# One tensor for the high and low halves of the normalised activations, wide high-weight matmuls for one glu and one conv tile, and reuse of SBUF scratch to pay for it

A Trainium2 kernel in raw Bass, reviewed for correctness before it was run.

## The reference

~~~python
import math
import jax, jax.numpy as jnp
from jax import lax
import numpy as np
D_MODEL = 1024
BATCH = 1
SEQ = 256
DEPTH = 2
N_MIXERS = 2
N_POOL_LAYERS = (DEPTH + 1) // 2
N_MOBA_LAYERS = DEPTH // 2
POOL_WINDOWS = (2, 4, 8, 16)
N_POOL_GROUPS = len(POOL_WINDOWS)
POOL_GROUP = D_MODEL // N_POOL_GROUPS
HEAD_DIM = 64
N_HEADS = D_MODEL // HEAD_DIM
MOBA_BLOCK = 256
MOBA_TOPK = 3
Q_CHUNK = 128
NUM_BUCKETS = 32
MAX_DISTANCE = 1024
D_FF = 4 * D_MODEL
EPS = 1e-6
def rmsnorm(x, g):
    xf = x.astype(jnp.float32)
    y = xf * lax.rsqrt(jnp.mean(xf * xf, axis=-1, keepdims=True) + EPS)
    return (y * g.astype(jnp.float32)).astype(x.dtype)
def modulate(h, shift, scale):
    return h * (1 + scale[:, None, :]) + shift[:, None, :]
def t5_bucket(dist):
    max_exact = NUM_BUCKETS // 2
    nf = jnp.maximum(dist, 1).astype(jnp.float32)
    large = max_exact + (jnp.log(nf / max_exact) / math.log(MAX_DISTANCE / max_exact)
                         * (NUM_BUCKETS - max_exact)).astype(jnp.int32)
    large = jnp.minimum(large, NUM_BUCKETS - 1)
    return jnp.where(dist < max_exact, dist, large)
def pool_mixer(h, w_pool, pool_scale):
    B, S, D = h.shape
    hf = h.astype(jnp.float32)
    cs = jnp.concatenate([jnp.zeros((B, 1, D), jnp.float32), jnp.cumsum(hf, axis=1)], axis=1)
    t = jnp.arange(S)
    groups = []
    for g, w in enumerate(POOL_WINDOWS):
        sl = slice(g * POOL_GROUP, (g + 1) * POOL_GROUP)
        cs_g = cs[:, :, sl]
        lo = jnp.maximum(t + 1 - w, 0)
        win_sum = cs_g[:, 1:] - jnp.take(cs_g, lo, axis=1)
        cnt = jnp.minimum(t + 1, w).astype(jnp.float32)[None, :, None]
        groups.append(win_sum / cnt - hf[:, :, sl])
    pooled = jnp.stack(groups, axis=2)
    y = jnp.einsum('bsgi,gio->bsgo', pooled, w_pool.astype(jnp.float32)).reshape(B, S, D)
    return (y * pool_scale.astype(jnp.float32)).astype(h.dtype)
def moba_attention(h, w_qkv, w_o, rel_bias):
    B, S, D = h.shape
    H, Dh, BL = N_HEADS, HEAD_DIM, MOBA_BLOCK
    qkv = h @ w_qkv
    q, k, v = jnp.split(qkv, 3, axis=-1)
    q = q.reshape(B, S, H, Dh).transpose(0, 2, 1, 3)
    k = k.reshape(B, S, H, Dh).transpose(0, 2, 1, 3)
    v = v.reshape(B, S, H, Dh).transpose(0, 2, 1, 3)
    nb = -(-S // BL)
    pad = nb * BL - S
    kb = jnp.pad(k, ((0, 0), (0, 0), (0, pad), (0, 0))).reshape(B, H, nb, BL, Dh)
    vb = jnp.pad(v, ((0, 0), (0, 0), (0, pad), (0, 0))).reshape(B, H, nb, BL, Dh)
    kmean = jnp.mean(kb.astype(jnp.float32), axis=3)
    top = min(MOBA_TOPK, nb - 1)
    scale = HEAD_DIM ** -0.5
    rb = rel_bias.astype(jnp.float32)
    rbT = rb.T
    bi = jnp.arange(B)[:, None, None]
    hi = jnp.arange(H)[None, :, None]
    hi4 = jnp.arange(H)[None, :, None, None]
    n_chunks = S // Q_CHUNK
    def chunk_fn(ci):
        s0 = ci * Q_CHUNK
        qf = lax.dynamic_slice_in_dim(q, s0, Q_CHUNK, axis=2).astype(jnp.float32)
        tq = s0 + jnp.arange(Q_CHUNK)
        own = s0 // BL
        k_own = lax.dynamic_index_in_dim(kb, own, axis=2, keepdims=False)
        v_own = lax.dynamic_index_in_dim(vb, own, axis=2, keepdims=False)
        dist_own = tq[:, None] - (own * BL + jnp.arange(BL))[None, :]
        bias_own = rb[t5_bucket(jnp.maximum(dist_own, 0))].transpose(2, 0, 1)[None]
        logit_own = jnp.einsum('bhqd,bhkd->bhqk', qf, k_own.astype(jnp.float32)) * scale + bias_own
        logit_own = jnp.where((dist_own >= 0)[None, None], logit_own, -jnp.inf)
        logits = []
        sel = []
        if top > 0:
            gate = jnp.einsum('bhqd,bhnd->bhqn', qf, kmean)
            past = jnp.arange(nb) < own
            gate = jnp.where(past[None, None, None], gate, -jnp.inf)
            _, idx = lax.top_k(gate, top)
            for r in range(top):
                idx_r = idx[..., r]
                k_sel = kb[bi, hi, idx_r]
                kpos = idx_r[..., None] * BL + jnp.arange(BL)
                dist = tq[None, None, :, None] - kpos
                bias_r = rbT[hi4, t5_bucket(jnp.maximum(dist, 0))]
                lg = jnp.einsum('bhqd,bhqkd->bhqk', qf, k_sel.astype(jnp.float32)) * scale + bias_r
                lg = jnp.where((idx_r < own)[..., None], lg, -jnp.inf)
                logits.append(lg)
                sel.append(idx_r)
        logits.append(logit_own)
        p = jax.nn.softmax(jnp.concatenate(logits, axis=-1), axis=-1)
        out = jnp.einsum('bhqk,bhkd->bhqd', p[..., top * BL:], v_own.astype(jnp.float32))
        for r in range(top):
            v_sel = vb[bi, hi, sel[r]]
            out = out + jnp.einsum('bhqk,bhqkd->bhqd', p[..., r * BL:(r + 1) * BL],
                                   v_sel.astype(jnp.float32))
        return out.astype(h.dtype)
    o = lax.map(chunk_fn, jnp.arange(n_chunks))
    o = o.transpose(1, 0, 3, 2, 4).reshape(B, S, D)
    return o @ w_o
def squared_relu_mlp(h, w_up, w_down):
    a = jax.nn.relu(h @ w_up)
    return (a * a) @ w_down
def first_inputs(seed: int = 0) -> dict:
    key = jax.random.key(seed)
    ks = jax.random.split(key, 16)
    f32 = jnp.float32
    D = D_MODEL
    nrm = lambda k, shape, s: jax.random.normal(k, shape, f32) * s
    return {
        "x": nrm(ks[0], (BATCH, SEQ, D), 1.0),
        "c": nrm(ks[1], (BATCH, D), 1.0),
        "rel_bias": nrm(ks[2], (NUM_BUCKETS, N_HEADS), 0.5),
        "w_mod": nrm(ks[3], (DEPTH, D, 6 * D), 0.5 * D ** -0.5),
        "b_mod": nrm(ks[4], (DEPTH, 6 * D), 0.02),
        "norm_mix": 1.0 + nrm(ks[5], (DEPTH, D), 0.02),
        "norm_mlp": 1.0 + nrm(ks[6], (DEPTH, D), 0.02),
        "w_pool": nrm(ks[7], (N_POOL_LAYERS, N_POOL_GROUPS, POOL_GROUP, POOL_GROUP), POOL_GROUP ** -0.5),
        "pool_scale": 1.0 + nrm(ks[8], (N_POOL_LAYERS, D), 0.05),
        "w_qkv": nrm(ks[9], (N_MOBA_LAYERS, D, 3 * D), D ** -0.5),
        "w_o": nrm(ks[10], (N_MOBA_LAYERS, D, D), D ** -0.5),
        "w_up": nrm(ks[11], (DEPTH, D, D_FF), D ** -0.5),
        "w_down": nrm(ks[12], (DEPTH, D_FF, D), D_FF ** -0.5),
        "norm_final": 1.0 + nrm(ks[13], (D,), 0.02),
    }
def first_block(x, c, rel_bias, w_mod, b_mod, norm_mix, norm_mlp, w_pool, pool_scale,
              w_qkv, w_o, w_up, w_down, norm_final):
    c_act = jax.nn.silu(c)
    for i in range(DEPTH):
        mod = c_act @ w_mod[i] + b_mod[i]
        sh1, sc1, g1, sh2, sc2, g2 = jnp.split(mod, 6, axis=-1)
        h = modulate(rmsnorm(x, norm_mix[i]), sh1, sc1)
        if i % N_MIXERS == 0:
            y = pool_mixer(h, w_pool[i // N_MIXERS], pool_scale[i // N_MIXERS])
        else:
            y = moba_attention(h, w_qkv[i // N_MIXERS], w_o[i // N_MIXERS], rel_bias)
        x = x + g1[:, None, :] * y
        h = modulate(rmsnorm(x, norm_mlp[i]), sh2, sc2)
        x = x + g2[:, None, :] * squared_relu_mlp(h, w_up[i], w_down[i])
    return rmsnorm(x, norm_final)
DEPTH_2 = 1
D_CONV = 1024
CONV_K = 31
D_RNN = 1280
LRU_HEADS = 16
LRU_BLOCK = D_RNN // LRU_HEADS
LRU_CONV_K = 4
LRU_C = 8.0
D_FF_2 = ((int(math.ceil(8 * D_MODEL / 3)) + 255) // 256) * 256
IN_SPLITS = (2 * D_CONV, D_RNN, D_RNN, D_MODEL, D_MODEL)
D_IN = sum(IN_SPLITS)
def rmsnorm_2(x, g):
    xf = x.astype(jnp.float32)
    y = xf * lax.rsqrt(jnp.mean(xf * xf, axis=-1, keepdims=True) + EPS)
    return (y * g.astype(jnp.float32)).astype(x.dtype)
def layernorm(x, g, b):
    xf = x.astype(jnp.float32)
    mu = jnp.mean(xf, axis=-1, keepdims=True)
    xc = xf - mu
    var = jnp.mean(xc * xc, axis=-1, keepdims=True)
    y = xc * lax.rsqrt(var + EPS) * g.astype(jnp.float32) + b.astype(jnp.float32)
    return y.astype(x.dtype)
def causal_depthwise_conv(u, w, b):
    k, c = w.shape
    u_pad = jnp.pad(u, ((0, 0), (k - 1, 0), (0, 0)))
    y = lax.conv_general_dilated(
        u_pad, w[:, None, :].astype(u.dtype), window_strides=(1,), padding='VALID',
        dimension_numbers=('NWC', 'WIO', 'NWC'), feature_group_count=c)
    return y + b.astype(u.dtype)
def _linear_recurrence_combine(left, right):
    a1, b1 = left
    a2, b2 = right
    return a1 * a2, a2 * b1 + b2
def rg_lru(xb, wa, ba, wx, bx, lam):
    bsz, s, d = xb.shape
    xf = xb.astype(jnp.float32)
    xh = xf.reshape(bsz, s, LRU_HEADS, LRU_BLOCK)
    r = jax.nn.sigmoid(jnp.einsum('bshi,hij->bshj', xh, wa.astype(jnp.float32)).reshape(bsz, s, d)
                       + ba.astype(jnp.float32))
    i = jax.nn.sigmoid(jnp.einsum('bshi,hij->bshj', xh, wx.astype(jnp.float32)).reshape(bsz, s, d)
                       + bx.astype(jnp.float32))
    log_a = -LRU_C * r * jax.nn.softplus(-lam.astype(jnp.float32))
    a = jnp.exp(log_a)
    mult = jnp.sqrt(-jnp.expm1(2.0 * log_a))
    bterm = mult * (i * xf)
    _, h = lax.associative_scan(_linear_recurrence_combine, (a, bterm), axis=1)
    return h.astype(xb.dtype)
def second_inputs(seed: int = 0) -> dict:
    key = jax.random.key(seed)
    ks = jax.random.split(key, 32)
    f32 = jnp.float32
    L = DEPTH_2
    def nrm(k, shape, fan_in, scale=1.0):
        return jax.random.normal(k, shape, f32) * (scale * fan_in ** -0.5)
    def small(k, shape, s=0.02):
        return jax.random.normal(k, shape, f32) * s
    x = jax.random.normal(ks[0], (BATCH, SEQ, D_MODEL), f32)
    a0 = jax.random.uniform(ks[16], (L, D_RNN), f32, 0.9, 0.999)
    lru_lambda = jnp.log(a0) - jnp.log1p(-a0)
    return {
        "x": x,
        "norm1_g": 1.0 + small(ks[1], (L, D_MODEL)),
        "w_in": nrm(ks[2], (L, D_MODEL, D_IN), D_MODEL),
        "b_in": small(ks[3], (L, D_IN)),
        "conv_dw_w": nrm(ks[4], (L, CONV_K, D_CONV), CONV_K),
        "conv_dw_b": small(ks[5], (L, D_CONV)),
        "conv_ln_g": 1.0 + small(ks[6], (L, D_CONV)),
        "conv_ln_b": small(ks[7], (L, D_CONV)),
        "conv_w_out": nrm(ks[8], (L, D_CONV, D_MODEL), D_CONV),
        "conv_b_out": small(ks[9], (L, D_MODEL)),
        "lru_conv_w": nrm(ks[10], (L, LRU_CONV_K, D_RNN), LRU_CONV_K),
        "lru_conv_b": small(ks[11], (L, D_RNN)),
        "lru_wa": nrm(ks[12], (L, LRU_HEADS, LRU_BLOCK, LRU_BLOCK), LRU_BLOCK),
        "lru_ba": small(ks[13], (L, D_RNN)),
        "lru_wx": nrm(ks[14], (L, LRU_HEADS, LRU_BLOCK, LRU_BLOCK), LRU_BLOCK),
        "lru_bx": small(ks[15], (L, D_RNN)),
        "lru_lambda": lru_lambda,
        "lru_w_out": nrm(ks[17], (L, D_RNN, D_MODEL), D_RNN),
        "w_mix_out": nrm(ks[18], (L, D_MODEL, D_MODEL), D_MODEL),
        "norm2_g": 1.0 + small(ks[19], (L, D_MODEL)),
        "ffn_w1": nrm(ks[20], (L, D_MODEL, D_FF_2), D_MODEL),
        "ffn_w3": nrm(ks[21], (L, D_MODEL, D_FF_2), D_MODEL),
        "ffn_w2": nrm(ks[22], (L, D_FF_2, D_MODEL), D_FF_2),
        "norm_f_g": 1.0 + small(ks[23], (D_MODEL,)),
    }
def second_block(x, norm1_g, w_in, b_in, conv_dw_w, conv_dw_b, conv_ln_g, conv_ln_b,
              conv_w_out, conv_b_out, lru_conv_w, lru_conv_b, lru_wa, lru_ba, lru_wx,
              lru_bx, lru_lambda, lru_w_out, w_mix_out, norm2_g, ffn_w1, ffn_w3, ffn_w2,
              norm_f_g):
    split_idx = list(np.cumsum(IN_SPLITS)[:-1])
    for l in range(DEPTH_2):
        h = rmsnorm_2(x, norm1_g[l])
        z = h @ w_in[l] + b_in[l]
        z_glu, z_rx, z_rg, z_ga, z_gb = jnp.split(z, split_idx, axis=-1)
        u = z_glu[..., :D_CONV] * jax.nn.sigmoid(z_glu[..., D_CONV:])
        u = causal_depthwise_conv(u, conv_dw_w[l], conv_dw_b[l])
        u = jax.nn.silu(layernorm(u, conv_ln_g[l], conv_ln_b[l]))
        y_a = u @ conv_w_out[l] + conv_b_out[l]
        xb = causal_depthwise_conv(z_rx, lru_conv_w[l], lru_conv_b[l])
        hb = rg_lru(xb, lru_wa[l], lru_ba[l], lru_wx[l], lru_bx[l], lru_lambda[l])
        y_b = (hb * jax.nn.gelu(z_rg, approximate=True)) @ lru_w_out[l]
        m = jax.nn.sigmoid(z_ga) * y_a + jax.nn.sigmoid(z_gb) * y_b
        x = x + m @ w_mix_out[l]
        h = rmsnorm_2(x, norm2_g[l])
        x = x + (jax.nn.silu(h @ ffn_w1[l]) * (h @ ffn_w3[l])) @ ffn_w2[l]
    return rmsnorm_2(x, norm_f_g)
def setup_inputs(seed=0):
    out = dict(first_inputs(seed))
    for name, value in second_inputs(seed + 1).items():
        if name != "x":
            out[name + "_2"] = value
    return out
def reference(
    x, c, rel_bias, w_mod, b_mod, norm_mix, norm_mlp, w_pool, pool_scale, w_qkv, w_o, w_up,
    w_down, norm_final, norm1_g_2, w_in_2, b_in_2, conv_dw_w_2, conv_dw_b_2, conv_ln_g_2,
    conv_ln_b_2, conv_w_out_2, conv_b_out_2, lru_conv_w_2, lru_conv_b_2, lru_wa_2, lru_ba_2,
    lru_wx_2, lru_bx_2, lru_lambda_2, lru_w_out_2, w_mix_out_2, norm2_g_2, ffn_w1_2, ffn_w3_2,
    ffn_w2_2, norm_f_g_2,
):
    x = first_block(
        x, c, rel_bias, w_mod, b_mod, norm_mix, norm_mlp, w_pool, pool_scale, w_qkv, w_o, w_up,
        w_down, norm_final,
    )
    return second_block(
        x, norm1_g_2, w_in_2, b_in_2, conv_dw_w_2, conv_dw_b_2, conv_ln_g_2, conv_ln_b_2,
        conv_w_out_2, conv_b_out_2, lru_conv_w_2, lru_conv_b_2, lru_wa_2, lru_ba_2, lru_wx_2,
        lru_bx_2, lru_lambda_2, lru_w_out_2, w_mix_out_2, norm2_g_2, ffn_w1_2, ffn_w3_2,
        ffn_w2_2, norm_f_g_2,
    )
_drawn_inputs = setup_inputs
def setup_inputs(seed=0):
    import zlib
    import numpy as np
    out = dict(_drawn_inputs(seed))
    spreads = {}
    factors = {'norm_mix': 7.384,
     'norm_mlp': 3.835,
     'pool_scale': 3.608,
     'norm1_g_2': 4.959,
     'b_in_2': 3.388,
     'conv_dw_b_2': 12.495,
     'conv_ln_g_2': 142.965,
     'conv_ln_b_2': 132.477,
     'conv_b_out_2': 92.867,
     'lru_conv_b_2': 12.586,
     'lru_ba_2': 55.546,
     'lru_bx_2': 46.045,
     'norm2_g_2': 17.816,
     'norm_f_g_2': 23.239}
    for name, (base, spread) in spreads.items():
        noise = np.random.default_rng([zlib.crc32(name.encode()), seed]).standard_normal(out[name].shape)
        drawn = base * np.exp(spread * noise) if base else spread * noise
        out[name] = __import__('jax').numpy.asarray(drawn.astype(out[name].dtype))
    for name, factor in factors.items():
        out[name] = (out[name] * factor).astype(out[name].dtype)
    return out
~~~

## The kernel before

This version passed the check below.

Parts that the change does not touch are left out, as marked.

~~~python
from contextlib import ExitStack, contextmanager
import math
import numpy as np
import concourse.bass as bass
from concourse import mybir
ALU = mybir.AluOpType
ACT = mybir.ActivationFunctionType
AX = mybir.AxisListType
F32 = mybir.dt.float32
F32R = mybir.dt.float32r
P = 128
SEQ = 256
D = 1024
DC = D // P
FFC = 4 * D // P
RC = 1280 // P
F2C = 2816 // P
HEADS, HD = 16, 64
EPS = 1e-6
WINDOWS = (2, 4, 8, 16)
TAPS, RTAPS = 31, 4
UT = 8
PAIR = 2 * UT * P
RAW = 4
HL = 4
LINE, HALF = 128, 16
ROW = 288
HI_LEAD = 4
LO_LEAD = 3
ONCE = {"down0": 3, "down1": 2}
PHASES = [("pool", 2, 8), ("up0", 32, 32), ("down0", 32, 8), ("qkv", 24, 24), ("o", 8, 8),
          ("up1", 32, 32), ("down1", 32, 8), ("glu", 16, 16), ("rx", 10, 10), ("rg", 10, 10),
          ("gates", 8, 20), ("gb", 8, 8), ("ga", 8, 8), ("lru", 10, 8), ("conv", 8, 8),
          ("mix", 8, 8), ("ffn", 44, 44), ("w2", 22, 8)]
GLU_SPLIT = 16
POOL_TAPS = 2
RG_SPLIT = 8
WHOLE = ("rg", "gb", "ga", "lru")
ACT_READS = ("rg", "gates", "gb", "ga")
U0, B0, T0, A0, NATIVE = {}, {}, {}, {}, set()
def _phases():
    units = tiles = by_vector = by_scalar = turned = 0
    for name, u, t in PHASES:
        U0[name], B0[name], T0[name], A0[name] = units, tiles + turned, by_vector, by_scalar
        if name == "glu":
            B0[name], turned = tiles + 2, 2
            NATIVE.update(range(units + GLU_SPLIT, units + u))
        if name in WHOLE:
            NATIVE.update(range(units + (RG_SPLIT if name == "rg" else 0), units + u))
        units, tiles = units + u, tiles + t
        if name == "rg":
# ... lines 52 to 57 left out
N_UNITS = _phases()
N_PAIRS = N_UNITS // 2
# ... lines 60 to 68 left out
MOD_ORDER = (1, 0, 2, 4, 3, 5)
MODS = 48
MOD_FIRST = 20
def second_half(chunks):
    return [(m, k) for m in range(4, 8) for k in range(chunks)]
LRU_TILES, LAST_TILES = second_half(RC), second_half(F2C)
LRU_UNIT, LAST_UNIT = ({m: len(t) // UT + max(n for n, mk in enumerate(t) if mk[0] == m) // UT for m in range(4, 8)}
# ... lines 76 to 78 left out
VEC = {}
# ... lines 80 to 88 left out
NVEC = _columns()
# ... lines 90 to 98 left out
GATES = gate_stream()
GATE_UNITS = 8
LAST_TAPS = (TAPS - 1) * (DC - POOL_TAPS)
REC_AT = (1, 3, 5, 7, 9, 10, 11, 12, 13, 14)
MULT_AT = 3
HB_AT = (6, 7, 8, 9, 10, 11, 12, 13, 14, 15)
TAPS_AT = {"glu": [0, 0, 0, 0, 0, 1, 1, 1] + 8 * [2],
# ... lines 106 to 108 left out
SUM_AT = 9
TAPS_AT["gb"][-1] = LAST_TAPS
GATE_AT = [(n * GATE_UNITS // len(GATES),
            n - sum(t * GATE_UNITS // len(GATES) < n * GATE_UNITS // len(GATES) for t in range(len(GATES))))
           for n in range(len(GATES))]
GATE_DONE = [GATE_AT[n][0] for n, g in enumerate(GATES) if g[4]]
ROWS = 4
SLOTS = 5
BATCHES = [((SC1, SH1, G1), g) for g in range(4)] + [((SC2, SH2), g) for g in range(4)]
HEAD = len(BATCHES)
BATCHES += [(48 + 8 * G1, None), (48 + 8 * SC2, None)]
ROW_COUNT = [ROWS if g is None else len(kinds) for kinds, g in BATCHES]
MOD_AT = {("up0", 20): HEAD, ("up0", 28): HEAD + 1}
COLS_AT = {("up0", 22): HEAD, ("up0", 30): HEAD + 1}
# ... lines 123 to 127 left out
DOTS = [(48 + 8 * SH2, p) for p in range(4)]\
    + [(base, p) for p in range(4) for base in (8 * G2, 48 + 8 * SC1, 48 + 8 * SH1)]\
    + [(48 + 8 * G2, p) for p in range(4)]
DOTS_AT = {("up0", 9 + 3 * d): d for d in range(4)}
DOTS_AT.update({("down0", 8 * p + at): 4 + 3 * p + n for p in range(4) for n, at in enumerate((1, 2, 5))})
DOTS_AT.update({("down1", 8 * p): 16 + p for p in range(4)})
PIECES = [("rows", q) for q in range(MOD_FIRST)] + [("dots", d) for d in range(4)]\
    + [("rows", q) for q in range(MOD_FIRST, MOD_FIRST + 2 * ROWS)] + [("dots", d) for d in range(4, 20)]
ROWS_PIECE = [n for n, (kind, _) in enumerate(PIECES) if kind == "rows"]
DOTS_PIECE = [n for n, (kind, _) in enumerate(PIECES) if kind == "dots"]
PIECES_AFTER = [4, 5, 6, 7, 8, 10, 12, 13, 15, 16, 16, 17, 18, 19, 20, 22, 23, 24, 26, 27, 28, 30, 31, 32, 48, 49, 50, 51]
def pieces_after(p):
    return [MOD_FIRST + n for n, after in enumerate(PIECES_AFTER) if after == p]
def build(nc, weights, w_mod, w_dots, c_row, x_in, vectors, rel_bias, buckets, inv_count, identity, out):
    scratch = nc.dram_tensor("bias_by_distance", [HEADS, 384], F32, kind="Internal").ap()
    with ExitStack() as ctx:
        def sb(name, shape, dt=F32, where=ctx):
            return where.enter_context(nc.sbuf_tensor(name, shape, dt))
        def sem(name):
            return ctx.enter_context(nc.semaphore(name))
        def half_line(name, where=ctx):
            where.enter_context(nc.sbuf_tensor(f"{name}_half_line", [P, HALF], F32, align_bytes=LINE))
        raw = sb("raw", [P, RAW, PAIR])
        w_hi = ctx.enter_context(nc.sbuf_tensor("w_hi", [P, HL, UT * P], F32R, align_bytes=LINE))
        w_lo = sb("w_lo", [P, HL, UT * P], F32R)
        x = sb("x", [P, DC, SEQ])
        half_line("xg_lo")
        xg_lo = sb("xg_lo", [P, DC, ROW], F32R)
        with ExitStack() as part:
            half_line("xg_hi", part)
            xg_hi = sb("xg_hi", [P, DC, ROW], F32R, part)
        sb("behind_xg_hi", [P, DC * ROW + 2 * HALF])
        vec = sb("vec", [P, NVEC])
        modv = sb("modv", [P, 96])
        gain = sb("gain", [P, 4, DC])
        gate0 = sb("gate0", [P, DC])
        gain1 = sb("gain1", [P, DC])
        ones = sb("ones", [P, P])
        ident = sb("ident", [P, P])
        pick = sb("pick", [P, ROWS])
        rstd = sb("rstd", [P, SEQ + 2])
        rstd1 = sb("rstd1", [P, SEQ])
        var = sb("var", [P, SEQ])
        newt = sb("newt", [P, 2, SEQ])
        acc = sb("acc", [P, SEQ])
        acc2 = sb("acc2", [P, SEQ])
        sq = sb("sq", [P, 2, SEQ])
        ab = sb("ab", [P, 2, SEQ + 2])
        sp = sb("sp", [P, 8, RC])
        first = ExitStack()
        cz = sb("cz", [P, DC, 64], F32, first)
        mod_raw = sb("mod_raw", [P, SLOTS, DC * SEQ], F32, first)
        c_all = sb("c_all", [P, D], F32, first)
        mod_row = sb("mod_row", [P, 2, SEQ], F32, first)
        ub = sb("ub", [P, 2, SEQ], F32, first)
        sb2 = sb("sb2", [P, 2, SEQ], F32, first)
        with ExitStack() as part:
            PADW = SEQ + 16
            h_pad = sb("h_pad", [P, DC, PADW], F32, part)
            s2 = sb("s2", [P, DC, PADW], F32, part)
            s4 = sb("s4", [P, 6, PADW], F32, part)
            s8 = sb("s8", [P, 4, PADW], F32, part)
            s16 = sb("s16", [P, 2, PADW], F32, part)
            invc = sb("invc", [P, 4, 16], F32, part)
            rbx = sb("rbx", [33, HEADS], F32, part)
            bkt = sb("bkt", [33, 384], F32, part)
            bydist = sb("bydist", [HEADS, 384], F32, part)
            half_line("pool", part)
            pool_w_hi = sb("pool_w_hi", [P, 2, UT * P], F32R, part)
            pool_w_lo = sb("pool_w_lo", [P, 2, UT * P], F32R, part)
            pool_hi = sb("pool_hi", [P, DC, SEQ], F32R, part)
            pool_lo = sb("pool_lo", [P, DC, SEQ], F32R, part)
        with ExitStack() as part:
            half_line("hid", part)
            hid = sb("hid", [P, 2, FFC, SEQ], F32R, part)
            hid_hi, hid_lo = hid[:, 0], hid[:, 1]
        with ExitStack() as part:
            qT = sb("qT", [P, 2, SEQ], F32, part)
            kT = sb("kT", [P, 2, SEQ], F32, part)
            vT = sb("vT", [P, 2, SEQ], F32, part)
            vtok = sb("vtok", [P, 2, SEQ], F32, part)
            toep = sb("toep", [P, 2, 2, 384], F32, part)
            logit = sb("logit", [P, 2, 384], F32, part)
            prob = sb("prob", [P, 2, 384], F32, part)
            probn = sb("probn", [P, 2, 384], F32, part)
            pT = sb("pT", [P, 2, 384], F32, part)
            smx = sb("smx", [P, 2, 8], F32, part)
            half_line("o", part)
# ... lines 216 to 218 left out
        with ExitStack() as part:
            RXW = SEQ + RTAPS - 1
            UW = SEQ + TAPS - 1
# ... lines 222 to 243 left out
        four = [ctx.enter_context(nc.psum_tensor(f"bank{b}", [P, 512], F32)) for b in range(4)]
        s_banks = ctx.enter_context(nc.psum_tensor("s_banks", [P, 2, 512], F32))
        banks = four + [s_banks[:, e, :] for e in range(2)] + [ctx.enter_context(nc.psum_tensor(f"bank{b}", [P, 512], F32)) for b in (6, 7)]
# ... lines 247 to 325 left out
        y_scaled, yout_done, stored = sem("y_scaled"), sem("yout_done"), sem("stored")
        def col(name, k, n=1):
            return vec[:, VEC[name] + k:VEC[name] + k + n]
        def loop_units(eng, name, step, end=None):
# ... lines 330 to 338 left out
            for v in tail:
                step(v // 8, v % 8)
        def out_bank(name, v):
            if name in ("down0", "down1"):
                return banks[v % 2]
# ... lines 344 to 382 left out
        def _(sp):
# ... lines 384 to 407 left out
            sp.dma_start(rbx[0:32, :], rel_bias).then_inc(small_in, 16)
            sp.dma_start(bkt[:], buckets).then_inc(small_in, 16)
            sp.dma_start(ident[:], identity).then_inc(small_in, 16)
            sp.dma_start(invc[:].rearrange("p g n -> p (g n)"), inv_count).then_inc(inv_in, 16)
# ... lines 412 to 416 left out
            sp.wait_ge(bias_cp, 1)
            sp.dma_start(scratch, bydist[:]).then_inc(bias_out, 16)
            pieces(5)
            pair(2, 2)
# ... lines 421 to 430 left out
            def toeplitz(a):
                if a >= 2:
                    sp.wait_ge(logit_done, a - 1)
                for seg, base in ((slice(0, 128), 128), (slice(128, 384), 0)):
                    src = bass.AP(scratch.tensor, base + 2 * 384 * a,
                                  [[1, P], [384, 2], [1, seg.stop - seg.start]])
                    sp.dma_start(toep[:, a % 2, :, seg], src).then_inc(toep_in[a % 2], 16)
            sp.wait_ge(bias_out, 16)
            p0 = U0["qkv"] // 2
            for n in range(12):
# ... lines 441 to 465 left out
        def _(pool):
            nc.gpsimd.memset(cz[:], 0.0).then_inc(consts, 1)
            nc.gpsimd.memset(ones[:], 1.0).then_inc(consts, 1)
            nc.gpsimd.memset(rstd[:, SEQ:SEQ + 2], 1.0).then_inc(consts, 1)
            pool.wait_ge(consts, 3)
            nc.gpsimd.memset(rbx[32:33, :], -1e30).then_inc(consts, 1)
            pool.wait_ge(consts, 4)
            for t in (h_pad, s2, s4, s8):
                nc.gpsimd.memset(t[:, :, 0:16], 0.0).then_inc(consts, 1)
            pool.wait_ge(pe_units, U0["glu"])
            nc.gpsimd.memset(rx[:, :, 0:RTAPS - 1], 0.0).then_inc(pads, 1)
            nc.gpsimd.memset(u[:, :, 0:TAPS - 1], 0.0).then_inc(pads, 1)
            pool.wait_ge(pads, 2)
            def pool_product(k):
                if k > 2:
                    pool.wait_ge(pool_tap, POOL_TAPS * (k - 2))
                for e in range(POOL_TAPS):
                    m = DC - POOL_TAPS + e
                    nc.gpsimd.tensor_tensor(pool_prod[:, k % 2, e, :], u[:, m, k:k + SEQ],
                                            col("dw_w", DC * k + m).broadcast_to((P, SEQ)), ALU.mult).then_inc(pool_mult, 1)
            def pool_add(k):
                pool.wait_ge(pool_mult, POOL_TAPS * k)
# ... lines 488 to 500 left out
        def _(pe):
            def product(dst, slot, s, r_hi, r_lo, start, stop, w=(w_hi, w_lo)):
                by_high(dst, slot, s, r_hi, r_lo, start, w)
                return by_low(dst, slot, s, r_hi, stop, w)
            def by_high(dst, slot, s, r_hi, r_lo, start, w=(w_hi, w_lo)):
                hi = w[0][:, slot, s * P:(s + 1) * P]
                pe.matmul(dst, hi, r_hi, start=start, stop=False, skip_group_check=True)
                pe.matmul(dst, hi, r_lo, start=False, stop=False, skip_group_check=True)
            def by_high_once(bank, slot, s, both, start):
                pe.matmul(bank.rearrange("p (a n) -> p a n", a=2), w_hi[:, slot, s * P:(s + 1) * P], both, start=start, stop=False,
                          skip_group_check=True)
            def by_low(dst, slot, s, r_hi, stop, w=(w_hi, w_lo)):
                lo = w[1][:, slot, s * P:(s + 1) * P]
                return pe.matmul(dst, lo, r_hi, start=False, stop=stop, skip_group_check=True)
# ... lines 515 to 556 left out
            def pool_group(g):
                unit_ready("pool", 0, g // 2)
                pe.wait_ge(pool_in, g + 1)
                if g:
                    pe.wait_ge(tile_read, 2 * g)
                for m in (2 * g, 2 * g + 1):
                    for kk in range(2):
# ... lines 564 to 584 left out
            pe.wait_ge(small_in, 48)
            pe.matmul(banks[0][0:HEADS, 0:384], rbx[:], bkt[:], start=True, stop=True).then_inc(bias_mm, 1)
            pe.wait_ge(pick_done, 1)
            cols(0)
# ... lines 589 to 622 left out
            def bank_free(name, i, j):
                if name == "qkv":
                    pe.wait_ge(tile_read, T0[name] + 8 * i + j - 2)
                elif name == "up0" and i == 0 and j in (4, 5, 6):
                    pe.wait_ge(*((mod_read, HEAD), (tile_read, T0["up0"]), (mod_copied, HEAD))[j - 4])
                elif name in ("rx", "rg", "conv", "mix") or name == "glu" and 8 * i + j >= 4:
                    pe.wait_ge(*freed(name, 8 * i + j))
                else:
                    pe.wait_ge(tile_read, 8 * i + (T0[name] + j - 3))
            def first_two(name, r_hi, r_lo, n, ready, between=None):
                early_chunks = DC - 2
                for part in (range(0, early_chunks), range(early_chunks, DC)):
                    if part[0] and between is not None:
                        between()
                    for j in range(2):
                        dst, slot = out_bank(name, j), (U0[name] + j) % HL
                        if part[0] == 0:
                            high_ready(name, 0, j)
                            bank_free(name, 0, j)
                        for k in part:
                            if j == 0:
                                pe.wait_ge(ready[0], ready[1] + k + 1)
                            by_high(dst[:, 0:n], slot, k, r_hi[:, k, 0:n], r_lo[:, k, 0:n], k == 0)
                        if part[0] == 0:
                            low_ready(name, 0, j)
                        for k in part:
                            mm = by_low(dst[:, 0:n], slot, k, r_hi[:, k, 0:n], k == DC - 1)
                        if part[-1] == DC - 1:
                            mm.then_inc(pe_units, 1)
            def whole(name, i, j, r_hi, r_lo, n):
                high_ready(name, i, j)
                bank_free(name, i, j)
                dst = out_bank(name, 8 * i + j if name in ("up0", "qkv") else j)
                for k in range(DC):
                    by_high(dst[:, 0:n], (U0[name] + j) % HL, k, r_hi[:, k, 0:n], r_lo[:, k, 0:n], k == 0)
                low_ready(name, i, j)
                for k in range(DC):
                    mm = by_low(dst[:, 0:n], (U0[name] + j) % HL, k, r_hi[:, k, 0:n], k == DC - 1)
                mm.then_inc(pe_units, 1)
            def down(name, i, j):
                high_ready(name, i, j)
                base = 0 if name == "down0" else 32
                dst = out_bank(name, j // 4)
                if j % 4 == 0:
                    pe.wait_ge(tile_read, 2 * i + (T0[name] + j // 4 - (1 if not isinstance(i, int) or i or j else 3)))
                for s in range(UT):
                    k = 8 * (j % 4) + s
                    if j < 4:
                        pe.wait_ge(hid_lo_done, base + k + 1)
                    if isinstance(i, int) and 8 * i + j < ONCE[name]:
                        by_high_once(dst[:, :], (U0[name] + j) % HL, s, hid[:, :, k, :], k == 0)
                    else:
                        by_high(dst[:, 0:SEQ], (U0[name] + j) % HL, s, hid_hi[:, k, :], hid_lo[:, k, :], k == 0)
                low_ready(name, i, j)
                for s in range(UT):
                    k = 8 * (j % 4) + s
# ... lines 679 to 689 left out
            def up_phase(name):
                if name == "up0":
                    pe.wait_ge(tile_read, T0[name])
                pe.wait_ge(shift_done, 4 if name == "up0" else 6)
                def step(i, j):
# ... lines 695 to 749 left out
            def o_part(j, chunks):
                unit_ready("o", 0, j)
                pe.wait_ge(tile_read, T0["o"] + max(0, j - 3))
                for k in chunks:
                    pe.wait_ge(o_lo_done, k + 1)
# ... lines 755 to 835 left out
            def lru(v):
# ... lines 837 to 847 left out
                mm.then_inc(pe_units, 1)
            def halves(name, v, per, r_hi, r_lo, ready):
                h, r = v // per, v % per
                high_ready(name, v // 8, v % 8)
                for s in range(UT):
# ... lines 853 to 855 left out
                    if r == 0 and s < 4:
                        pe.wait_ge(*((tile_read, T0[name] + m - 3) if name == "w2" else freed(name, m)))
                    by_high(out_bank(name, m)[:, 0:SEQ], (U0[name] + v) % HL, s, r_hi[:, k, :], r_lo[:, k, :], k == 0)
                low_ready(name, v // 8, v % 8)
# ... lines 860 to 863 left out
            for v in range(10):
                lru(v)
                if v == 3:
                    pe.wait_ge(stat_in, 2)
                    pe.matmul(stat_bank[:, 0:SEQ], ones[:], acc[:], start=True, stop=False)
                    pe.wait_ge(stat_in, 3)
                    pe.matmul(stat_bank[:, 0:SEQ], ones[:], acc2[:], start=False, stop=True).then_inc(stat_mm, 1)
                if v == 6:
                    stats((stat_in, 4), acc2)
# ... lines 873 to 900 left out
        def _(act):
            def split(name, i, j):
# ... lines 903 to 907 left out
                if not isinstance(i, int):
                    act.wait_ge(pe_units, 8 * i + at - HL + 1)
                elif 8 * i + at >= U0["up0"] + HL:
                    act.wait_ge(pe_units, slot_user(8 * i + at) + 1)
                act.activation(pool_w_hi[:, at, :] if name == "pool" and at < 2 else w_hi[:, at % HL, :], raw[:, slot, (at % 2) * UT * P:(at % 2 + 1) * UT * P],
                               ACT.Copy).then_inc(hi_done, 1)
            def mod_copy(b):
# ... lines 915 to 917 left out
                row_bank = row_banks[b % 2 if b < HEAD else 0]
                act.activation(mod_row[:, b % 2, :], row_bank[:, 0:SEQ], ACT.Copy).then_inc(mod_copied, 1)
            def mod_work(name, v):
                if (name, v) in MOD_AT:
# ... lines 922 to 932 left out
            act.activation(cz[:, :, 31:32], vec[:, VEC["c"]:VEC["c"] + DC].rearrange("p (c a) -> p c a", a=1),
                           ACT.Silu).then_inc(c_act, 1)
            act.activation(sp[:, 0, :], col("lam", 0, RC), ACT.Abs).then_inc(c_act, 1)
            act.wait_ge(c_act, 2)
            act.activation(sp[:, 1, :], sp[:, 0, :], ACT.Exp, scale=-1.0).then_inc(c_act, 1)
# ... lines 938 to 1097 left out
            for v in range(16):
# ... lines 1099 to 1105 left out
                if v % 2 == 1:
# ... lines 1107 to 1111 left out
                    else:
                        act.wait_ge(pe_units, U0["glu"] + v + 1)
                        src = out_bank("glu", v)[:, 0:SEQ]
                    act.activation(sq[:, m % 2, :], src, ACT.Sigmoid, bias=col("b_in", v)).then_inc(z_done, 1)
                elif m >= 1:
                    first_tap(m - 1)
# ... lines 1118 to 1140 left out
            for v in range(GATE_UNITS):
                while g < 20 and GATE_DONE[g] == v:
                    m, which = g // 2, g % 2
                    act.wait_ge(pe_units, U0["gates"] + v + 1)
                    act.activation((rt, ig)[which][:, m, :], out_bank("gates", g)[:, 0:SEQ], ACT.Sigmoid,
                                   bias=col(("ba", "bx")[which], m)).then_inc(act_read, 1)
                    g += 1
                split("gates", 0, v)
# ... lines 1149 to 1164 left out
            def ln_activate(m):
                act.activation(y[:, m, :], y[:, m, :], ACT.Silu, bias=col("ln_b", m), scale=col("ln_g", m)).then_inc(ln_silu, 1)
                act.wait_ge(ln_silu, m + 1)
                act.activation(xg_hi[:, m, 0:SEQ], y[:, m, :], ACT.Copy).then_inc(ln_hi, 1)
            act.wait_ge(ln_c, 1)
            act.activation(u[:, :, 0:SEQ], y[:], ACT.Square).then_inc(ln_sq, 1)
# ... lines 1171 to 1179 left out
            for m in range(8):
                split("conv", 0, m)
                act.wait_ge(m_done, m + 1)
                act.activation(act_hi[:, m, :], sga[:, m, :], ACT.Copy).then_inc(act_hi_done, 1)
            for m in range(8):
                res_square("mix", 4, 0, m, lambda m: col("norm2", m))
                split("mix", 0, m)
            def ffn(i, j):
                if j % 2 == 0:
                    act.wait_ge(tile_read, 8 * i + (T0["ffn"] + j + 1))
                    act.activation(sq[:, (j // 2) % 2, :], ab[:, 0, 0:SEQ], ACT.Silu).then_inc(f_silu, 1)
                split("ffn", i, j)
            for j in range(8):
# ... lines 1193 to 1201 left out
            for v in range(22):
                for m in W2_DONE.get(v, ()):
                    res_square("w2", 5, 0, m, None)
                    act.activation(yout[:, m, :], x[:, m, :], ACT.Copy, scale=col("norm_f", m)).then_inc(y_scaled, 1)
                split("w2", v // 8, v % 8)
            root(9)
        @block.vector
        def _(ve):
# ... lines 1210 to 1214 left out
            def split(name, i, j):
# ... lines 1216 to 1221 left out
                ve.tensor_tensor(lo, raw[:, slot, (at % 2) * UT * P:(at % 2 + 1) * UT * P], hi.bitcast(F32), ALU.subtract).then_inc(lo_done, 1)
            def rsqrt(n, dst, first=True):
                ve.wait_ge(root_done, n)
                link(ve.tensor_tensor(newt[:, 0, :], newt[:, 1, :], newt[:, 1, :], ALU.mult))
# ... lines 1226 to 1303 left out
            W, EDGE = slice(16, 16 + SEQ), slice(16, 32)
# ... lines 1305 to 1320 left out
            def pool_residual(g):
                ve.wait_ge(pool_mm, g + 1)
                for m in (2 * g, 2 * g + 1):
                    ve.scalar_tensor_tensor(x[:, m, :], pool_bank[:, SEQ * (m % 2):SEQ * (m % 2 + 1)], gate0[:, m:m + 1], x[:, m, :],
                                            ALU.mult, ALU.add).then_inc(tile_read, 1)
            def operand(g, b):
                mod_group(b)
# ... lines 1328 to 1348 left out
            ve.wait_ge(bias_mm, 1)
            ve.tensor_copy(bydist[:], banks[0][0:HEADS, 0:384]).then_inc(bias_cp, 1)
            ve.wait_ge(consts, 8)
            ve.wait_ge(inv_in, 16)
# ... lines 1353 to 1375 left out
            def evict(name, i, j):
                ve.wait_ge(pe_units, 8 * i + (U0[name] + j + 1))
                src = out_bank(name, 8 * i + j if name == "up0" else j)
                ve.tensor_tensor(ab[:, j % 2, :], src[:, 0:SEQ + 2], rstd[:], ALU.mult).then_inc(tile_read, 1)
            def hidden(name, i, j):
                base = 0 if name == "up0" else 32
                t = 8 * i + j
                ve.wait_ge(hid_hi_done, 8 * i + (base + j + 1))
                ve.wait_ge(sq2_done, 8 * i + (base + j + 1))
                ve.tensor_tensor(chunk(hid_lo, t), sb2[:, j % 2, :], chunk(hid_hi, t).bitcast(F32),
                                 ALU.subtract).then_inc(hid_lo_done, 1)
                if isinstance(i, int):
                    mod_work(name, t)
            def up(name, i, j):
                evict(name, i, j)
                t = 8 * i + j
                if not isinstance(t, int) or t > (0 if name == "up1" else 7):
                    split(name, i, j)
                elif t in (5, 6):
                    split(name, 0, t + 1)
                hidden(name, i, j)
            def first_units():
                split("pool", 0, 4)
                evict("up0", 0, 0)
                evict("up0", 0, 1)
                split("pool", 0, 5)
                hidden("up0", 0, 0)
                evict("up0", 0, 2)
                split("pool", 0, 6)
                hidden("up0", 0, 1)
                evict("up0", 0, 3)
                hidden("up0", 0, 2)
                split("up0", 0, 5)
                hidden("up0", 0, 3)
            def up_phase(name, n):
                if name == "up1":
                    split(name, 0, 0)
                variance(n, n, stat_bank)
                if name == "up0":
                    split("pool", 0, 3)
                rsqrt(n, rstd[:, 0:SEQ])
                if name == "up0":
                    first_units()
                unrolled = 32 if name == "up0" else 16
                for v in range(4 if name == "up0" else 0, unrolled):
# ... lines 1421 to 1425 left out
            def clear(n, two=False):
                ve.memset(acc[:], 0.0).then_inc(acc_done, 1)
                if two:
                    ve.memset(acc2[:], 0.0).then_inc(acc2_done, 1)
            def residual(name, i, j, gate):
                m = 2 * i + j
                dst, src = chunk(x, m), out_bank(name, j)[:, 0:SEQ]
                if gate is None:
                    ve.tensor_tensor(dst, src, dst, ALU.add).then_inc(tile_read, 1)
                else:
                    g = modv[:, gate + m:gate + m + 1] if isinstance(m, int) else modv[:, bass.ds(m + gate, 1)]
                    if name in ONCE and isinstance(m, int) and m == 0:
                        link(ve.scalar_tensor_tensor(dst, out_bank(name, j)[:, SEQ:2 * SEQ], g, dst, ALU.mult, ALU.add))
                    ve.scalar_tensor_tensor(dst, src, g, dst, ALU.mult, ALU.add).then_inc(tile_read, 1)
            def finish(name, n, i, j, gains):
                m = 2 * i + j
# ... lines 1442 to 1449 left out
                if name == "down1":
                    ve.wait_ge(acc2_done, 2 * i + (j + 1))
                    ve.tensor_tensor(acc2[:], acc2[:], sq[:, 1, :], ALU.add).then_inc(acc2_done, 1)
                ve.tensor_tensor(acc[:], acc[:], sq[:, 0 if name == "down1" else j % 2, :], ALU.add).then_inc(acc_done, 1)
            def down(name, n, i, j, gate, gains):
                mod_work(name, 8 * i + j)
# ... lines 1456 to 1494 left out
            def projected(j, part):
                v = 3 * j + part
                ve.wait_ge(pe_units, U0["qkv"] + v + 1)
                if v >= 2:
                    ve.wait_ge(qkv_done, v - 1)
                ve.tensor_tensor(ab[:, v % 2, :], out_bank("qkv", v)[:, 0:SEQ + 2], rstd[:], ALU.mult).then_inc(tile_read, 1)
                if v:
                    split("qkv", v // 8, v % 8)
# ... lines 1503 to 1518 left out
                if j < DC:
                    projected(j, 2)
            split("o", 0, 0)
            o_low(DC - 1)
            make_gain(3, 48 + 8 * SC2, col("norm_mlp", 8, DC))
            ve.wait_ge(gain_done, HEAD + 5)
            shift(48 + 8 * SH2)
            clear(2)
            for j in range(8):
                ve.wait_ge(pe_units, U0["o"] + j + 1)
                residual("o", 0, j, 48 + 8 * G1)
                if j:
                    split("o", 0, j)
                    finish("o", 2, 0, j - 1, lambda m: gain[:, 3, one(m)])
            finish("o", 2, 0, 7, lambda m: gain[:, 3, one(m)])
            up_phase("up1", 4)
            clear(3, two=True)
            for v in range(32):
                down("down1", 3, v // 8, v % 8, 48 + 8 * G2, lambda m: gain1[:, one(m)])
            def scaled(name, v, w=SEQ):
                ve.wait_ge(pe_units, U0[name] + v + 1)
                ve.tensor_tensor(ab[:, v % 2, 0:SEQ], out_bank(name, v)[:, 0:SEQ], rstd[:, 0:SEQ], ALU.mult).then_inc(tile_read, 1)
            def recurrent_conv(m):
                ve.wait_ge(rtap_done, m + 1)
                t = rec_sum(m)
                for k in (1, 2):
                    link(ve.scalar_tensor_tensor(t, rx[:, m, k:k + SEQ], col("rw", RC * k + m), t, ALU.mult, ALU.add))
                ve.scalar_tensor_tensor(t, rx[:, m, 3:3 + SEQ], col("rw", RC * 3 + m), t, ALU.mult, ALU.add)\
                    .then_inc(xb_done, 1)
            def low(n, m, src, ready):
                ve.wait_ge(*ready)
                ve.wait_ge(act_hi_done, n + 1)
                ve.tensor_tensor(act_lo[:, m, :], src, act_hi[:, m, :].bitcast(F32), ALU.subtract).then_inc(act_lo_done, 1)
            def xb_low(m):
                low(m, m, rec_sum(m), (xb_done, m + 1))
            def taps(n0, n1):
                for n in range(n0, min(n1, LAST_TAPS)):
                    pair, k, m = n // (2 * (TAPS - 1)), n % (2 * (TAPS - 1)) // 2 + 1, n % 2
                    m += 2 * pair
                    if k == 1:
                        ve.wait_ge(ytap_done, 2 * pair + 2)
                    if n > 1:
                        ve.wait_ge(tap_done, n - 1)
# ... lines 1562 to 1569 left out
            for v in range(16):
# ... lines 1571 to 1579 left out
                if v == 8:
                    ve.tensor_copy(var[:], acc2[:]).then_inc(var_done, 1)
                if v == 9:
                    rsqrt(6, rstd1[:])
# ... lines 1584 to 1591 left out
                if v < 8:
                    ve.scalar_tensor_tensor(h32[:, v, :], x[:, v, :], gain1[:, v:v + 1], rstd[:, 0:SEQ], ALU.mult, ALU.mult).then_inc(h32_done, 1)
                if v % 2 == 1:
                    ve.wait_ge(z_done, m + 1)
# ... lines 1596 to 1648 left out
            def gated(m):
                ve.wait_ge(pe_units, U0["lru"] + (5 if m < 4 else LRU_UNIT[m] + 1))
                if m == 0:
                    ve.wait_ge(act_read, A0["ga"] + 8)
                ve.tensor_tensor(sgb[:, m, :], out_bank("lru", m)[:, 0:SEQ], sgb[:, m, :], ALU.mult).then_inc(tile_read, 1)
            def ln_scale(n):
                c = slice(2 * n, 2 * n + 2)
                ve.tensor_tensor(y[:, c, :], y[:, c, :], sq[:, 0:1, :].broadcast_to((P, 2, SEQ)), ALU.mult).then_inc(ln_n, 1)
            def ln_low(m):
                ve.wait_ge(ln_hi, m + 1)
                ve.tensor_tensor(xg_lo[:, m, 0:SEQ], y[:, m, :], xg_hi[:, m, 0:SEQ].bitcast(F32), ALU.subtract).then_inc(ln_lo, 1)
            ve.wait_ge(tap_done, LAST_TAPS)
            ve.wait_ge(pool_tap, POOL_TAPS * (TAPS - 1))
            ve.tensor_reduce(acc2[:], over_chunks(y[:, 4:8, :]), AX.X, ALU.add).then_inc(stat_in, 1)
            ve.wait_ge(h32_done, DC)
            final_gain(0, 4)
# ... lines 1665 to 1668 left out
            ve.wait_ge(ln_sq, 1)
            ve.tensor_reduce(acc2[:], over_chunks(u[:, :, 0:SEQ]), AX.X, ALU.add).then_inc(stat_in, 1)
            split("lru", 0, 7)
            norm(8, 7, sq[:, 0, :])
            ln_scale(0)
            for m in range(4):
                gated(m)
            for n in range(1, 4):
                ln_scale(n)
            split("lru", 1, 0)
            for m in range(3):
                ln_low(m)
            gated(4)
            split("lru", 1, 1)
            for m in range(3, 5):
                ln_low(m)
            gated(5)
            for m in range(5, 8):
                ln_low(m)
            split("conv", 0, 0)
            gated(6)
            gated(7)
            for m in range(8):
                ve.wait_ge(pe_units, U0["conv"] + m + 1)
                ve.scalar_tensor_tensor(sga[:, m, :], out_bank("conv", m)[:, 0:SEQ], col("cb", m), sga[:, m, :], ALU.add,
                                        ALU.mult).then_inc(tile_read, 1)
                if m:
                    split("conv", 0, m)
                if m:
                    low(RC + m - 1, m - 1, sga[:, m - 1, :], (m_done, m))
                ve.wait_ge(tile_read, T0["conv"] + m + 1)
                ve.tensor_tensor(sga[:, m, :], sga[:, m, :], sgb[:, m, :], ALU.add).then_inc(m_done, 1)
            low(RC + 7, 7, sga[:, 7, :], (m_done, 8))
            clear(4)
            for m in range(8):
                ve.wait_ge(pe_units, U0["mix"] + m + 1)
                residual("mix", 0, m, None)
                split("mix", 0, m)
                if m:
                    finish("mix", 4, 0, m - 1, lambda m: col("norm2", m))
            finish("mix", 4, 0, 7, lambda m: col("norm2", m))
            def ffn(i, j):
                t = 8 * i + (T0["ffn"] + j + 1)
                ve.wait_ge(pe_units, 8 * i + (U0["ffn"] + j + 1))
                ve.tensor_tensor(ab[:, j % 2, 0:SEQ], out_bank("ffn", j)[:, 0:SEQ], rstd[:, 0:SEQ], ALU.mult).then_inc(tile_read, 1)
                if not isinstance(i, int) or i or j:
                    split("ffn", i, j)
                if j % 2 == 1:
                    m, b = 4 * i + j // 2, (j // 2) % 2
                    ve.wait_ge(tile_read, t)
                    ve.wait_ge(f_silu, m + 1)
                    ve.tensor_tensor(newt[:, b, :], ab[:, 1, 0:SEQ], sq[:, b, :], ALU.mult).then_inc(f_prod, 1)
                    ve.wait_ge(f_prod, m + 1)
                    ve.tensor_copy(chunk(f_hi, m), newt[:, b, :]).then_inc(f_hi_done, 1)
# ... lines 1723 to 1742 left out
            for c in range(0, DC, 2):
                ve.tensor_tensor(yout[:, c:c + 2, :], yout[:, c:c + 2, :],
                                 rstd[:, 0:SEQ].rearrange("p (a n) -> p a n", a=1).broadcast_to((P, 2, SEQ)), ALU.mult).then_inc(yout_done, 1)
def bucket_table():
    t = np.zeros((33, 384), np.float32)
# ... lines 1748 to 1818 left out
def layouts(inputs):
# ... lines 1820 to 1838 left out
    return {
# ... lines 1840 to 1847 left out
        "inv_count": np.tile((1.0 / np.minimum(np.arange(1, 17)[None, :], np.array(WINDOWS)[:, None])).astype(np.float32).reshape(1, 64),
# ... lines 1849 to 1851 left out
def kernel(**inputs):
# ... lines 1853 to 1857 left out
    args = [nc.dram_tensor(k, a.shape, mybir.dt.from_np(a.dtype), kind="ExternalInput").ap() for k, a in arrays.items()]
    out = nc.dram_tensor("y_out", (D, SEQ), F32, kind="ExternalOutput").ap()
# ... lines 1860 to 1863 left out
~~~

## The change

The high and low parts of the normalised activations move into one tensor, `xg`. A single 512-column matmul per chunk can then multiply the high weights by both parts, with the two products landing in the two halves of a PSUM bank. This is done for `("glu", 2)` and `("conv", 2)`, and the vector engine adds the halves afterwards; the same trick is cut back to one unit in `down0` and `down1`. The wider rows are paid for by letting `mod_row` share storage with `rstd1` and `acc2`, and by letting `bkt` and `bydist` live in `ab` before the first eviction.

~~~diff
--- before.py
+++ after.py
@@ -23,12 +23,13 @@
 PAIR = 2 * UT * P
 RAW = 4
 HL = 4
 LINE, HALF = 128, 16
-ROW = 288
+ROW = 320
 HI_LEAD = 4
 LO_LEAD = 3
-ONCE = {"down0": 3, "down1": 2}
+ONCE_XG = (("glu", 2), ("conv", 2))
+ONCE = {"down0": 1, "down1": 1}
 PHASES = [("pool", 2, 8), ("up0", 32, 32), ("down0", 32, 8), ("qkv", 24, 24), ("o", 8, 8),
           ("up1", 32, 32), ("down1", 32, 8), ("glu", 16, 16), ("rx", 10, 10), ("rg", 10, 10),
           ("gates", 8, 20), ("gb", 8, 8), ("ga", 8, 8), ("lru", 10, 8), ("conv", 8, 8),
           ("mix", 8, 8), ("ffn", 44, 44), ("w2", 22, 8)]
@@ -150,14 +151,12 @@
         raw = sb("raw", [P, RAW, PAIR])
         w_hi = ctx.enter_context(nc.sbuf_tensor("w_hi", [P, HL, UT * P], F32R, align_bytes=LINE))
         w_lo = sb("w_lo", [P, HL, UT * P], F32R)
         x = sb("x", [P, DC, SEQ])
-        half_line("xg_lo")
-        xg_lo = sb("xg_lo", [P, DC, ROW], F32R)
-        with ExitStack() as part:
-            half_line("xg_hi", part)
-            xg_hi = sb("xg_hi", [P, DC, ROW], F32R, part)
-        sb("behind_xg_hi", [P, DC * ROW + 2 * HALF])
+        ctx.enter_context(nc.sbuf_tensor("xg_half_line", [P, HALF], F32, align_bytes=2 * LINE))
+        xg = sb("xg", [P, 2, DC, ROW], F32R)
+        xg_hi, xg_lo = xg[:, 0], xg[:, 1]
+        sb("behind_xg", [P, 2 * HALF])
         vec = sb("vec", [P, NVEC])
         modv = sb("modv", [P, 96])
         gain = sb("gain", [P, 4, DC])
         gate0 = sb("gate0", [P, DC])
@@ -165,21 +164,21 @@
         ones = sb("ones", [P, P])
         ident = sb("ident", [P, P])
         pick = sb("pick", [P, ROWS])
         rstd = sb("rstd", [P, SEQ + 2])
-        rstd1 = sb("rstd1", [P, SEQ])
+        late = sb("late", [P, 2, SEQ])
+        rstd1, acc2 = late[:, 0], late[:, 1]
         var = sb("var", [P, SEQ])
         newt = sb("newt", [P, 2, SEQ])
         acc = sb("acc", [P, SEQ])
-        acc2 = sb("acc2", [P, SEQ])
         sq = sb("sq", [P, 2, SEQ])
         ab = sb("ab", [P, 2, SEQ + 2])
         sp = sb("sp", [P, 8, RC])
         first = ExitStack()
         cz = sb("cz", [P, DC, 64], F32, first)
         mod_raw = sb("mod_raw", [P, SLOTS, DC * SEQ], F32, first)
         c_all = sb("c_all", [P, D], F32, first)
-        mod_row = sb("mod_row", [P, 2, SEQ], F32, first)
+        mod_row = late
         ub = sb("ub", [P, 2, SEQ], F32, first)
         sb2 = sb("sb2", [P, 2, SEQ], F32, first)
         with ExitStack() as part:
             PADW = SEQ + 16
@@ -189,10 +188,9 @@
             s8 = sb("s8", [P, 4, PADW], F32, part)
             s16 = sb("s16", [P, 2, PADW], F32, part)
             invc = sb("invc", [P, 4, 16], F32, part)
             rbx = sb("rbx", [33, HEADS], F32, part)
-            bkt = sb("bkt", [33, 384], F32, part)
-            bydist = sb("bydist", [HEADS, 384], F32, part)
+            bkt, bydist = (ab[0:n].rearrange("p a n -> p (a n)")[:, 0:384] for n in (33, HEADS))
             half_line("pool", part)
             pool_w_hi = sb("pool_w_hi", [P, 2, UT * P], F32R, part)
             pool_w_lo = sb("pool_w_lo", [P, 2, UT * P], F32R, part)
             pool_hi = sb("pool_hi", [P, DC, SEQ], F32R, part)
@@ -653,9 +651,12 @@
                 high_ready(name, i, j)
                 bank_free(name, i, j)
                 dst = out_bank(name, 8 * i + j if name in ("up0", "qkv") else j)
                 for k in range(DC):
-                    by_high(dst[:, 0:n], (U0[name] + j) % HL, k, r_hi[:, k, 0:n], r_lo[:, k, 0:n], k == 0)
+                    if isinstance(i, int) and (name, 8 * i + j) in ONCE_XG:
+                        by_high_once(dst[:, :], (U0[name] + j) % HL, k, xg[:, :, k, 0:n], k == 0)
+                    else:
+                        by_high(dst[:, 0:n], (U0[name] + j) % HL, k, r_hi[:, k, 0:n], r_lo[:, k, 0:n], k == 0)
                 low_ready(name, i, j)
                 for k in range(DC):
                     mm = by_low(dst[:, 0:n], (U0[name] + j) % HL, k, r_hi[:, k, 0:n], k == DC - 1)
                 mm.then_inc(pe_units, 1)
@@ -1395,8 +1396,9 @@
                     split(name, 0, t + 1)
                 hidden(name, i, j)
             def first_units():
                 split("pool", 0, 4)
+                ve.wait_ge(bias_out, 16)
                 evict("up0", 0, 0)
                 evict("up0", 0, 1)
                 split("pool", 0, 5)
                 hidden("up0", 0, 0)
@@ -1536,9 +1538,14 @@
             for v in range(32):
                 down("down1", 3, v // 8, v % 8, 48 + 8 * G2, lambda m: gain1[:, one(m)])
             def scaled(name, v, w=SEQ):
                 ve.wait_ge(pe_units, U0[name] + v + 1)
-                ve.tensor_tensor(ab[:, v % 2, 0:SEQ], out_bank(name, v)[:, 0:SEQ], rstd[:, 0:SEQ], ALU.mult).then_inc(tile_read, 1)
+                dst, src = ab[:, v % 2, 0:SEQ], out_bank(name, v)[:, 0:SEQ]
+                if (name, v) in ONCE_XG:
+                    link(ve.tensor_copy(dst, out_bank(name, v)[:, SEQ:2 * SEQ]))
+                    link(ve.tensor_tensor(dst, src, dst, ALU.add))
+                    src = dst
+                ve.tensor_tensor(dst, src, rstd[:, 0:SEQ], ALU.mult).then_inc(tile_read, 1)
             def recurrent_conv(m):
                 ve.wait_ge(rtap_done, m + 1)
                 t = rec_sum(m)
                 for k in (1, 2):
@@ -1689,9 +1696,14 @@
             gated(6)
             gated(7)
             for m in range(8):
                 ve.wait_ge(pe_units, U0["conv"] + m + 1)
-                ve.scalar_tensor_tensor(sga[:, m, :], out_bank("conv", m)[:, 0:SEQ], col("cb", m), sga[:, m, :], ALU.add,
+                src = out_bank("conv", m)[:, 0:SEQ]
+                if ("conv", m) in ONCE_XG:
+                    link(ve.tensor_copy(ab[:, 0, 0:SEQ], out_bank("conv", m)[:, SEQ:2 * SEQ]))
+                    link(ve.tensor_tensor(ab[:, 0, 0:SEQ], src, ab[:, 0, 0:SEQ], ALU.add))
+                    src = ab[:, 0, 0:SEQ]
+                ve.scalar_tensor_tensor(sga[:, m, :], src, col("cb", m), sga[:, m, :], ALU.add,
                                         ALU.mult).then_inc(tile_read, 1)
                 if m:
                     split("conv", 0, m)
                 if m:
~~~

## The check

The check is the build for the chip, then a run in the instruction-level simulator with its race detector on. The run must end, and the outputs must be finite and agree with the reference within bounds. The ways it can end:

A. it passes
B. a data race: two accesses to the same memory (SBUF, PSUM or DRAM) that nothing orders, a PSUM bank conflict among them
C. a semaphore race: a wait that different increments can meet, or an increment or clear that is not ordered with a wait and can change what the wait sees
D. deadlock or hang: instructions wait on each other for ever, whether the build finds the cycle, the simulator stops, or the run times out
E. NaN or inf turns up in an output or on the way
F. wrong values: finite, but they differ from the reference by more than the check allows
G. a read of memory that was never written or still holds another tile's data, or an access out of bounds
H. the build refuses the kernel: no space, an operand or instruction that the hardware rules do not allow, or a check of the builder such as low-precision accumulation
I. the chip stops the program with an error

## The review, before the run

**`ab` holding `bkt` and `bydist`.** This is the riskiest reuse, because the two views overlap each other on partitions 0–15.
- The order is: DMA into `bkt`, PE read after `pe.wait_ge(small_in, 48)`, vector write of `bydist` after `ve.wait_ge(bias_mm, 1)`, then DMA out after `sp.wait_ge(bias_cp, 1)`.
- The first visible later writer is `evict("up0", 0, 0)`, now behind `ve.wait_ge(bias_out, 16)`. One DMA adds 16 to that semaphore, so the value is unambiguous.
- The wait cannot deadlock. The scratch DMA is issued before `pair(2, 2)`, and `split("pool", 0, 4)` just ahead of the wait already needs that pair.
- 384 columns fit in 2·258 = 516, and the rows are contiguous, so the rearrange is legal.
- Residual doubt: an early use of `ab` in lines not shown.

**`late` shared by `mod_row`, `rstd1` and `acc2`.**
- The last `mod_row` batch is `HEAD + 1`, copied at `("up0", 28)` and consumed at `("up0", 30)`.
- `acc2` is first cleared by `clear(3, two=True)`, after `up_phase("up1", 4)`. The wait `acc2_done >= 2*i + (j + 1)` starts from that single clear, so no earlier counted use exists.
- `rstd1` is written by `rsqrt(6, rstd1[:])` in glu. PE order plus the many `pe_units` waits between separate the two lives.

**PSUM for the wide tiles.**
- `xg[:, :, k, 0:n]` with n = 256 gives 2·256 = 512 fp32 columns, exactly one bank, within the limit on the Trainium skill's PSUM page.
- `start` is set only at k == 0 and covers all 512 columns. `by_low` then accumulates into columns 0–255, so both halves are written before they are read.
- glu 2 waits for `tile_read` at T0−1, which is down1 tile 6. With the turn of two that is the earlier user of the same bank. conv 2 waits on `freed`.
- The next writer of either bank waits on a read count that still rises once per tile, after both PSUM reads have been linked.

**Vector additions.**
- The copy, add and final multiply are separated by `link`, so same-engine read-after-write is covered.
- Each instruction has only one PSUM input. The copy moves the second half to SBUF before the add.
- For glu 2 the scratch is `ab[:, 0]`, which the old code wrote at the same point. For conv 2, `ab` was last used by earlier scaled tiles. `gated(0)` has already waited for `act_read` at `A0["ga"] + 8`, so ACT is past those reads. ffn writes `ab` later on the same engine.
- `(ab + cb) * sga` keeps the old operand order.

**`ONCE` reduced to 1.** Only unit 0 (k = 0–7) fills the second half. Later units accumulate into the first half. `residual` still adds both for m == 0. The sum is the same.

**Layout.**
- `xg` and its padding take 16 + 5120 + 32 = 5168 floats against 4656 before. That is +2048 bytes, or up to 128 more for the 256-byte alignment.
- Removing the separate `mod_row` gives 2048 bytes back while `first` is open. The pool part loses another 3072 bytes. By rough count it was the old peak, about 1 KiB above the `hid` part, so both should fit.
- After `first` closes, the late tensors have 2 KiB less room. Their allocations are not shown, and a rough sum of them comes close to the limit.
- `hid_lo` chunk 0 now overlays `pool_w_hi`. That write follows PE's up0 tile 0, after every pool matmul.
- Late tensors shift by 2 KiB against `ub`, `sb2` and `hid`. The visible early writer, the pad memsets, waits for `pe_units >= U0["glu"]`, by which time down1 is finished.

**Shapes and numerics.** `xg_hi` and `xg_lo` are used as sliced views, as `hid_hi` and `hid_lo` already are. The three products are unchanged; only the summation order of hi·lo differs, which is negligible.

**Least trusted place:** SBUF room for the late part, then hidden early uses of `ab`.

Chances: A 80%, B 5%, C 1%, D 2%, E 1%, F 4%, G 1%, H 5%, I 1%.

Forecast: A.

## The result

The version passed the check. It also gave the right result on a Trainium2 chip.

## Which parts matter

Each of these was run through the same check:

- the change without its part at lines 657 to 1399 (from `by_high(dst[:, 0:n], (U0[name] + j) % HL, k, r_hi[:, k, 0:n], r_lo[:, `) of the kernel before: passed the check
- the change without its part at lines 1540 to 1693 (from `ve.tensor_tensor(ab[:, v % 2, 0:SEQ], out_bank(name, v)[:, 0:SEQ], rst`) of the kernel before: passed the check

## Why

The passing run settles the forecast. The two part-removed runs show which changed lines that pass did not depend on.

**`ab` as `bkt` and `bydist`.** The visible order is a chain:
- PE reads `bkt` after `pe.wait_ge(small_in, 48)`.
- The vector engine writes `bydist` after `ve.wait_ge(bias_mm, 1)`. This matters because the two views overlap on partitions 0 to 15.
- The DMA reads `bydist` after `sp.wait_ge(bias_cp, 1)`.
- `ve.wait_ge(bias_out, 16)` precedes `evict("up0", 0, 0)`.

The last link was absent in the first part-removed run, together with the wide branch in `whole`, and that run passed. The wait is therefore not what this check needed. The eviction also follows `split("pool", 0, 4)`, which needs a pair that SP issues after the scratch DMA. Whether that orders the two, or a line left out above does, or the detector did not see the conflict, is not shown.

**Wide matmuls.** `xg[:, :, k, 0:n]` gives 2 × 256 = 512 fp32 columns, one full bank. `k == 0` starts the whole bank and `by_low` adds only into the first 256 columns. For glu 2, `bank_free` asks for `T0[name] + 2 - 3`, which is T0 − 1. That leaves at most the last of down1's eight tiles unread, so tile 6, which sat in `banks[0]`, has been read. The offset of 2 in `B0` fits a turn over four banks that puts glu 2 in bank 0, but the bank map is in lines left out. Taken by itself, a wait one lower would not show that tile 6 has been read (not run).

**Adding the halves.** `tensor_copy` brings the second half to SBUF, then the add reads one PSUM input, with `link` between the steps. `tile_read` rises once, after both PSUM reads, so the counts are as before. Incrementing on the copy as well would put later counts ahead by one for each such tile (not run).

**The two sides need not match to pass.**
- Without the vector additions, the high-weight by low-activation product is lost for glu 2 and conv 2, and the run passed. That term was below what the bounds see.
- Without the wide branch, the vector engine still added a second half that PE had not written for that tile, and the run passed. What lay there was finite and did no visible harm. If glu 2 is in bank 0 and no line left out writes that half in between, it would be the small product left by down1's unit 0, since later starts clear bits and not data. For conv 2 the bank is not shown.

So the pass does not prove the wide path's values to full precision.

**`late`.** `mod_row` is last used around `("up0", 30)`. `acc2` is first cleared in `clear(3, two=True)` after `up_phase("up1", 4)`, whose evictions wait on later PE units. `rstd1` comes later still, in glu. Clearing `acc2` before the last `mod_row` batch was consumed could have corrupted modulation columns or raised a race (not run).

**Room.** The build found space, so the larger `xg` and the dropped `mod_row`, `bkt` and `bydist` fit. Exact addresses in the late part are not shown.

## On a chip

The whole version also gave the right result on a Trainium2 chip, so nothing was left open for that one run. Neither part-removed version is shown on a chip. The Trainium skill's DMA page says completion is not first-in first-out per issuing engine, although on one queue of one DMA engine a later descriptor's completion means that an earlier one has finished reading. Whether that would order an eviction without the `bias_out` wait after the read of `bydist` depends on `pair`, whose body is left out.

## The review in hindsight

The forecast was right. The deciding steps were the 512-column count with a single start over the whole bank, the `tile_read` increment after both PSUM reads, and the lifetimes of `mod_row` and `acc2`.

The review called the `ab` reuse the riskiest and rested it on `ve.wait_ge(bias_out, 16)`; the version without that wait also passed, so the check did not turn on it. Reading it as the visible ordering was still correct.

The review also called only the summation order "negligible". It did not work out how small the high-by-low product itself is. That might have suggested that a missing addition in two tiles could escape the bounds, though the bounds themselves are not printed. The doubt over SBUF room was fair, since the late allocations are left out, and the build settled it.

## What to carry to other kernels

When a change splits a product into a large part and a small correction, a pass within bounds may say little about the correction: here the check passed with either the PE side or the vector side removed. Compare such a term directly, for instance against a reference for that one tile. When the second half of a PSUM bank is put to use, count the output columns, check that the start covers both halves, and release the bank only after both have been read. The Trainium skill's PSUM page adds that a VectorE instruction may take at most one tensor input from PSUM, so one `tensor_tensor` cannot add the two halves straight from PSUM.
